# A change to a kernel

A Trainium2 kernel in raw Bass. Each change is traced through the code before it is run; then its result is given, and at the end why.

## The inputs

From the reference program:

~~~python
D_MODEL = 1024
BATCH = 1
SEQ = 256
DEPTH = 4
N_MIXERS = 3
CHUNK = 64
NORM_EPS = 1e-6
RET_HEADS = 4
RET_QK_DIM = D_MODEL // RET_HEADS
RET_V_DIM = 2 * D_MODEL // RET_HEADS
RET_IN = 2 * RET_HEADS * RET_QK_DIM + 2 * RET_HEADS * RET_V_DIM
ROPE_BASE = 10000.0
CONV_WIDTH = 31
GLA_HEADS = 4
GLA_K_DIM = D_MODEL // 2 // GLA_HEADS
GLA_V_DIM = D_MODEL // GLA_HEADS
GLA_IN = 2 * GLA_HEADS * GLA_K_DIM + 2 * GLA_HEADS * GLA_V_DIM
GLA_GATE_RANK = 16
GLA_GATE_NORMALIZER = 16.0
D_FF = 4 * D_MODEL
N_RET = (DEPTH + 2) // 3
N_CONV = (DEPTH + 1) // 3
N_GLA = DEPTH // 3
F32 = jnp.float32
DEPTH_2 = 2
HEAD_DIM = 64
N_A_LAYERS = DEPTH_2 // 2
N_B_LAYERS = DEPTH_2 - N_A_LAYERS
DIFF_HEADS = D_MODEL // (2 * HEAD_DIM)
DIL_GROUPS = ((128, 1), (512, 4), (2048, 16))
N_GROUPS = len(DIL_GROUPS)
DIL_HEADS = D_MODEL // HEAD_DIM
D_FF_2 = 4 * D_MODEL
ROPE_THETA = 10000.0
BLOCK = 128
LAM_STD = 0.1
EPS = 1e-6
_drawn_inputs = setup_inputs
def setup_inputs(seed=0):
    out = dict(first_inputs(seed))
    for name, value in second_inputs(seed + 1).items():
        if name != "x":
            out[name + "_2"] = value
    return out
def setup_inputs(seed=0):
    import zlib
    import numpy as np
    out = dict(_drawn_inputs(seed))
    spreads = {}
    factors = {'conv_ln_bias': 2.82,
     'a_norm_2': 7.752,
     'a_q_gain_2': 8.0,
     'a_k_gain_2': 8.0,
     'a_lam_q1_2': 8.0,
     'a_lam_k1_2': 8.0,
     'a_lam_q2_2': 54.464,
     'a_lam_k2_2': 43.608,
     'a_sub_gain_2': 8.0,
     'kv_norm_2': 8.0,
     'kv_k_gain_2': 8.0,
     'b_norm_2': 8.0,
     'b_q_gain_2': 8.0,
     'm_norm_2': 4.738}
    for name, (base, spread) in spreads.items():
        noise = np.random.default_rng([zlib.crc32(name.encode()), seed]).standard_normal(out[name].shape)
        drawn = base * np.exp(spread * noise) if base else spread * noise
        out[name] = jnp.asarray(drawn.astype(out[name].dtype))
    for name, factor in factors.items():
        out[name] = (out[name] * factor).astype(out[name].dtype)
    return out
~~~

## The kernel

This version passes the check below. Parts that the changes do not touch are left out, as marked.

~~~python
from contextlib import ExitStack
import numpy as np
import concourse.bass as bass
from concourse import mybir
F32 = mybir.dt.float32
F32R = mybir.dt.float32r
BF16 = mybir.dt.bfloat16
I32 = mybir.dt.int32
ALU = mybir.AluOpType
ACT = mybir.ActivationFunctionType
AX = mybir.AxisListType
NR = 4
# ... lines 13 to 15 left out
EPS = 1e-6
# ... lines 17 to 21 left out
class Event:
    def __init__(self, sem, keys):
        self.sem = sem
        self.value = {k: n + 1 for n, k in enumerate(keys)}
        assert len(self.value) == len(keys)
        self.n = 0
    def __getitem__(self, key):
        return self.sem, self.value[key]
    def tick(self, key):
        self.n += 1
        assert self.value[key] == self.n, (key, self.n)
        return self.sem
class Own:
    def __init__(self, sem):
        self.sem = sem
        self.n = 0
    def tick(self):
        self.n += 1
        return self.sem
    def now(self):
        return self.sem, self.n
class Loads:
    def __init__(self, sem):
        self.sem = sem
# ... lines 46 to 49 left out
def program(nc, d, out):
    with ExitStack() as ctx:
        def sb(name, shape, dt=F32):
            return ctx.enter_context(nc.sbuf_tensor(name, shape, dt))
        def sem(name):
            return ctx.enter_context(nc.semaphore(name))
# ... lines 56 to 59 left out
        U = sb("U", [128, 8, 2, 2, 128], F32R)
# ... lines 61 to 69 left out
        st = sb("st", [128, 256])
        AR = sb("AR", [128, NAR])
        PS = ctx.enter_context(nc.psum_tensor("PS", [128, 4096], F32))
        def bank(b, n=1):
            return PS[:, b * 512:(b + n) * 512]
        class Arena:
            at = 0
        def take(*shape):
            n = int(np.prod(shape))
            a = AR[:, Arena.at:Arena.at + n]
            Arena.at += n
            assert Arena.at <= NAR, Arena.at
            if len(shape) == 2:
                a = a.rearrange("p (a b) -> p a b", b=shape[1])
            elif len(shape) == 3:
                a = a.rearrange("p (a b c) -> p a b c", b=shape[1], c=shape[2])
            return a
# ... lines 87 to 183 left out
        NORMED = range(8)
# ... lines 185 to 201 left out
        for S in every:
# ... lines 203 to 214 left out
        pairs = [(S, tt) for S in every for tt in range(2)]
        SQ = Event(sem("s_h_squares"), pairs)
        normed = [(S, tt) for S in NORMED for tt in range(2)]
        YSQ = Event(sem("s_y_squares"), [k + (j,) for k in normed for j in (0, 1)])
        YG = Event(sem("s_y_gain"), [k + (j,) for k in normed for j in (1, 0)])
        HN = Event(sem("s_h"), [(S, tt, j) for S in range(1, 13) for tt in range(2) for j in range(2)])
        roots = []
        for S in every:
            roots.append((S, "r"))
            if S in RETS or S == GLA:
                roots += [(S, "o", hh) for hh in range(4)]
# ... lines 226 to 232 stand in the diff
                roots += [(S, "y", tt) for tt in range(2)]
        MS = Event(sem("s_mean_square"), roots)
        RT = Event(sem("s_root"), roots)
        R = Event(sem("s_r"), every)
        gemms = []
        for S in every:
# ... lines 239 to 249 left out
        for S in every:
            last_chunk[S, "y"] = first[S + 1] - 1
        for S in RETS:
# ... lines 253 to 256 left out
        for S, n_all in ((DIFF, 3), (DIL, 9)):
            for n in range(n_all):
# ... lines 259 to 265 stand in the diff
        ONES = Event(sem("s_ones"), [0])
        in_mlp = [(S, f) for S in MLPS for f in range(16)]
# ... lines 268 to 284 left out
        def place_ret():
# ... lines 286 to 304 left out
            p.posi = take(256).bitcast(I32)
# ... lines 306 to 362 left out
        def place_diff():
# ... lines 364 to 375 left out
            p.xs = [xn, take(2, 1024)]
            p.sm = [take(2, 384) for _ in range(3)]
# ... lines 378 to 384 stand in the diff
            p = Place()
            Arena.at = 0
# ... lines 387 to 420 left out
        RG = Event(sem("s_ret_gate"), [(S, n, tt) for S in RETS for n in (2, 3) for tt in range(2)])
# ... lines 422 to 427 left out
        RON = Event(sem("s_ret_o_normed"), by_rows)
# ... lines 429 to 461 left out
        LN_UNITS = ((0, 1, 0, 128), (0, 1, 128, 256), (1, 1, 0, 256), (2, 2, 0, 256), (4, 2, 0, 256), (6, 2, 0, 256))
# ... lines 463 to 485 left out
        GV = Event(sem("s_gla_vg"), [(n, tt) for n in range(3) for tt in range(2)])
# ... lines 487 to 503 left out
        hn = [(DIFF, 0), (DIFF, 1)] + [(DIL, n) for n in range(6)]
        s_qk_gain = [Loads(sem(f"s_qk_gain{i}")) for i in range(2)]
        QK_GAIN = {(DIFF, 1): s_qk_gain[1][3]}
        for n, k in enumerate([hn[0]] + hn[2:]):
            QK_GAIN[k] = s_qk_gain[0][3 * (n + 1)]
        hn2 = [k + (tt,) for k in hn for tt in range(2)]
        hn4 = [k + (j,) for k in hn for j in range(4)]
# ... lines 511 to 517 stand in the diff
        AV = Event(sem("s_diff_v"), [0, 1])
        LV = Event(sem("s_dil_v"), [(g, tt) for g in range(3) for tt in range(2)])
        ALAM = Event(sem("s_diff_lam_sum"), [0])
# ... lines 521 to 527 left out
        MASKED = Event(sem("s_masked"), [(DIFF, hp) for hp in range(8)] + [(DIL, hh, 0) for hh in range(16)])
# ... lines 529 to 531 left out
        PTURN = Event(sem("s_probs_turned"), heads)
        PCOPY = Event(sem("s_probs_copied"), heads)
        VALUE = Event(sem("s_values"), heads)
# ... lines 535 to 540 stand in the diff
        s_dil_mask = Loads(sem("s_dil_mask"))
        L_GROUPS = [("q", g) for g in range(3)] + [("k", g) for g in range(3)] + [("v", g) for g in range(3)]
        LRC = Event(sem("s_dil_sum_r"), range(16))
# ... lines 544 to 546 left out
        def u_ap(k, tt):
            return U[:, k, tt, 0, :], U[:, k, tt, 1, :]
        def pe_program(e):
            def group_a(i, k2, a_h, a_l, b, begins, ends):
                w_h, w_l = split_half(whi, i, k2), split_half(wlo, i, k2)
                runs = [(a_h, w_h, 0), (a_h, w_h, 1), (a_h, w_l, 0), (a_h, w_l, 1), (a_l, w_h, 0), (a_l, w_h, 1)]
                for n, (a, w, nb) in enumerate(runs):
                    mm = e.matmul(bank(b + nb), a, w[:, nb * 512:(nb + 1) * 512],
                                  start=(begins and n < 2), stop=(ends and n >= 4))
                return mm
            def gemm_a(key, i0, nk, ap, banks, fresh=None, free=((), ()), begins=True, ends=True, k_first=0, after=None,
                       entry=None, rows=(0, 1)):
                for c in range(nk // 2):
# ... lines 560 to 567 left out
                    for k2, tt in order:
# ... lines 569 to 582 left out
                        elif ends and k == nk - 1:
# ... lines 584 to 675 left out
            def gemm_up_two(S):
                i0 = first[S]
                def upper(f, s, tt):
                    e.wait_ge(*HI[i0 + f, s])
                    w, b = split_half(whi, i0 + f, s), up_bank(f) + s
                    o = PS[:, b * 512 + tt * 256:b * 512 + tt * 256 + 256]
                    for k in range(8):
                        if f == 0 and s == 0 and k % 2 == 0:
                            e.wait_ge(*UL[(S, "in"), tt, k // 2])
                        e.matmul(o, w[:, k, :], U[:, k, tt, :, :], start=(tt == 0 and k == 0), stop=False, skip_group_check=True)
                def lower(f, s):
                    e.wait_ge(*lo_cut(i0 + f, s))
                    w, b = split_half(wlo, i0 + f, s), up_bank(f) + s
                    o = bank(b).rearrange("p (t l n) -> p t l n", t=2, l=2)[:, :, 0, :]
                    for k in range(8):
                        mm = e.matmul(o, w[:, k, :], U[:, k, :, 0, :], start=False, stop=(k == 7), skip_group_check=True)
                    mm.then_inc(USED.tick((i0 + f, s)), 1)
# ... lines 693 to 730 left out
            def pe_ret(S):
# ... lines 732 to 737 left out
                def scores(hh):
                    e.wait_ge(*ROT[S, 4 + hh])
                    e.wait_ge(*(RPT[S, hh - 1] if hh else ROT[S, 7]))
                    for s in range(2):
                        for k in range(2):
                            mm = e.matmul(PS[:, 4 * 512 + s * 256:4 * 512 + s * 256 + 256],
                                          p.kT[:, 2 * hh + k, s * 128:(s + 1) * 128], p.qT[:, 2 * hh + k, :],
                                          start=(k == 0), stop=(k == 1))
                    mm.then_inc(RSC.tick((S, hh)), 1)
# ... lines 747 to 757 left out
                def turn(hh, jj):
# ... lines 759 to 804 left out
            def pe_conv(S):
# ... lines 806 to 836 left out
                def sums(u, n):
# ... lines 838 to 848 left out
                sums(6, 1).then_inc(CSUM.tick("all"), 1)
# ... lines 850 to 854 left out
            def pe_gla(S):
# ... lines 856 to 886 left out
                def gate_chunk(j, mid=None):
# ... lines 888 to 891 left out
                    for kk, tt in order:
                        if mid is not None and (kk, tt) == (2, 0):
                            mid()
                        e.wait_ge(*lo_cut(i, kk // 2))
# ... lines 896 to 902 left out
                        if tt == 1 and kk % 2 == 1:
                            mm.then_inc(USED.tick((i, kk // 2)), 1)
                        elif (kh, kk, tt) == (1, 3, 0):
                            mm.then_inc(TOP.tick((S, n)), 1)
                def states(hh):
# ... lines 908 to 928 left out
                    for dd in range(2):
                        for tt in range(2):
                            lo, o = hh * 256 + tt * 128, 7 * 512 + dd * 256 + tt * 128
# ... lines 932 to 949 left out
                def turn(hh):
                    b = g_turn_bank[hh]
                    e.wait_ge(*GOG[hh, 1])
                    e.wait_ge(*(GST[2], GPT[3], GST[3], GST[3])[hh])
                    for kk in range(2):
                        for tt in range(2):
                            o, k = b * 512 + kk * 256 + tt * 128, 2 * hh + kk
                            tr = e.transpose(PS[:, o:o + 128], xn[:, tt, k * 128:(k + 1) * 128], ident[:, :])
                    tr.then_inc(GTO.tick(hh), 1)
# ... lines 959 to 967 left out
                turn(0)
                values(2)
                states(3)
                gemm_a((S, "y"), c0 + 12, 2, u_ap, (0, 2), fresh=lambda k, tt: [GOL[0]], free=([GV[2, 1]], [GNO[2, 1], GST[3]]),
                       ends=False, entry=lambda: turn(1))
                values(3)
                turn(2)
                gemm_a((S, "y"), c0 + 13, 2, u_ap, (0, 2), fresh=lambda k, tt: [GOL[1]], begins=False, ends=False, k_first=2)
                turn(3)
                gemm_last(S, lambda k, tt: u_ap(4 + k, tt), lambda k, tt: [GOL[2 + k // 2]])
            def turn_heads(key, qs, free):
                for j in range(4):
                    for ev in free[j]:
                        e.wait_ge(*ev)
                    for kk in range(2):
                        for tt in range(2):
                            if j == 0 and kk == 0:
                                e.wait_ge(*HROT[key + (tt,)])
                            k = 2 * j + kk
                            o = (4 + j) * 512 + kk * 256 + tt * 128
                            tr = e.transpose(PS[:, o:o + 128], qs[:, tt, k * 128:(k + 1) * 128], ident[:, :])
                    tr.then_inc(HTT.tick(key + (j,)), 1)
            def pe_diff(S):
                p, c0 = PD, first[S]
                k0, k1 = (S, 0), (S, 1)
# ... lines 993 to 996 left out
                        turn_heads(k0, p.qs[0], [[]] * 4)
                gemm_a((S, 2), c0 + 8, 8, u_ap, (0, 2), free=([HCP[k1 + (0,)]], [HCP[k1 + (1,)]]), after=v_product,
# ... lines 999 to 1005 stand in the diff
                            mm = e.matmul(PS[:, b * 512 + lo:b * 512 + hi], p.T[0][po:po + 64, hp, t * 128:t * 128 + 128],
                                          p.T[1][po:po + 64, hp, 0:hi - lo], start=True, stop=True)
                            if t == 1:
# ... lines 1009 to 1016 stand in the diff
                def values(hp):
                    s, o = hp % 2, 7 * 512 + (hp % 2) * 256
# ... lines 1019 to 1024 stand in the diff
                    e.matmul(PS[:, o:o + 128], p.aT[:, s, 0:128], p.v[:, 0, hs], start=True, stop=True)
                    e.matmul(PS[:, o + 128:o + 256], p.aT[:, s, 128:256], p.v[:, 0, hs], start=True, stop=False)
                    e.matmul(PS[:, o + 128:o + 256], p.aT[:, s, 256:384], p.v[:, 1, hs],
                             start=False, stop=True).then_inc(VALUE.tick((S, hp)), 1)
                def turn(q):
                    e.wait_ge(*AOG[q])
# ... lines 1031 to 1037 stand in the diff
                    i = c0 + 12 + q
                    e.wait_ge(*lo_cut(i, k2))
                    e.wait_ge(*AOL[q])
                    for tt in range(2):
# ... lines 1042 to 1060 stand in the diff
                def read_out(n):
                    return [[(HCP[S, n, tt] if n < 6 else LV[n - 6, tt])] for tt in range(2)]
                def turn_kv():
                    e.wait_ge(*HTC[S, 0, 3])
# ... lines 1065 to 1067 left out
                def beside(n, c):
                    m = n - 2
                    if 0 <= m < 6 and c == (1 if m == 1 else 0):
                        if m == 0:
                            free = [[]] * 4
                        elif m == 1:
                            free = [[UL[(S, "kv"), j // 2, j % 2]] for j in range(4)]
                        else:
                            free = [[HTC[S, m - 1, j]] for j in range(4)]
# ... lines 1077 to 1084 left out
                def scores(hh):
                    hp, po = hh // 2, 64 * (hh % 2)
                    if hh == 0:
                        e.wait_ge(*HTC[S, 5, 3])
                    else:
                        e.wait_ge(*MASKED[S, hh - 1, 0])
                    for g in range(3):
                        e.matmul(PS[:, 2048 + g * 256:2048 + g * 256 + 256], p.q_all[po:po + 64, g, hp, 128:256], p.kT[g][po:po + 64, hp, :],
                                 start=True, stop=True)
                    for g in range(3):
                        mm = e.matmul(PS[:, 2816 + g * 128:2944 + g * 128], p.q_all[po:po + 64, g, hp, 0:128], p.kT[g][po:po + 64, hp, 0:128],
                                      start=True, stop=True)
                    mm.then_inc(SCORE.tick((S, hh, 0)), 1)
                def turn(hh):
                    pp = p.prb[hh % 3]
                    e.wait_ge(*LPR[hh, 1])
                    if hh == 0:
                        e.wait_ge(*LV[2, 1])
                    else:
                        e.wait_ge(*PCOPY[S, hh - 1])
                    for i in range(9):
                        tr = e.transpose(PS[:, i * 128:i * 128 + 128], pp[:, i * 128:(i + 1) * 128], ident[:, :])
                    tr.then_inc(PTURN.tick((S, hh)), 1)
                def values(hh):
# ... lines 1109 to 1111 left out
                    e.wait_ge(*PCOPY[S, hh])
# ... lines 1113 to 1157 left out
        def act_program(e):
            done = [0]
            def hi_half():
# ... lines 1161 to 1166 left out
                e.activation(split_half(whi, i, x), raw_halves(i)[x], ACT.Copy).then_inc(HI.tick((i, x)), 1)
# ... lines 1168 to 1170 left out
            def hi_of(i0, n):
                hi_to(i0 + n - 1 + NS)
            def root(key, tmp):
                e.wait_ge(*MS[key])
                e.activation(tmp, tmp, ACT.Sqrt).then_inc(RT.tick(key), 1)
# ... lines 1176 to 1202 left out
            def y_squares(S, tt, between=lambda: None):
                e.wait_ge(*(YSQ[S, 0, 1] if tt else SQ[S, 1]))
                e.wait_ge(*rows_done((S, "y"), tt))
# ... lines 1206 to 1213 left out
                e.wait_ge(*MS[S, "y", tt])
                e.activation(tmp, tmp, ACT.Sqrt, scale=st[:, 26 + tt:27 + tt] if S in MLPS else 1.0 / 1024,
                             bias=st[:, 201:202]).then_inc(RT.tick((S, "y", tt)), 1)
# ... lines 1217 to 1227 left out
            def act_mlp(S):
                for f in range(16):
# ... lines 1230 to 1234 left out
                    e.activation(m_t[f % 2].rearrange("p (s n) -> p s n", s=4), a[:, :, 1, :], ACT.Copy).then_inc(MT.tick((S, f)), 1)
# ... lines 1236 to 1254 left out
            def act_ret(S):
# ... lines 1256 to 1276 left out
                def gate(n):
                    for tt in range(2):
                        e.wait_ge(*R[S])
                        e.wait_ge(*rows_done((S, n), tt))
                        e.activation(p.g[:, tt, (n - 2) * 1024:(n - 1) * 1024], bank(2 * tt, 2), ACT.Silu,
                                     scale=st[:, 4 + tt:5 + tt]).then_inc(RG.tick((S, n, tt)), 1)
                def values(hh):
# ... lines 1284 to 1289 left out
                    for tt in range(2):
                        e.activation(p.o[hh][tt].rearrange("p a n -> p (a n)"), bank(5 + tt), ACT.Copy,
                                     scale=st[:, 20 + tt:21 + tt]).then_inc(RON.tick((S, hh, tt)), 1)
                def turn(hh, jj):
                    e.wait_ge(*RTO[S, hh, jj])
                    e.activation(p.oH[hh][:, 2 * jj:2 * jj + 2, :, :], bank(o_bank[hh % 2][jj]).rearrange("p (k t n) -> p k t n", k=2, t=2),
                                 ACT.Copy).then_inc(ROH.tick((S, hh, jj)), 1)
# ... lines 1297 to 1333 left out
            def act_conv(S):
# ... lines 1335 to 1379 left out
                e.activation(p.shift, PS[:, 5 * 512:5 * 512 + 256], ACT.Copy, scale=1.0 / 384).then_inc(CSH.tick(0), 1)
# ... lines 1381 to 1391 left out
                e.activation(p.dm, PS[:, 6 * 512:6 * 512 + 256], ACT.Copy, scale=1.0 / 1024).then_inc(CDM.tick(0), 1)
                e.wait_ge(*MS[S, "ln"])
                e.activation(p.rsd, p.rsd, ACT.Sqrt, bias=st[:, 201:202]).then_inc(RT.tick((S, "ln")), 1)
                e.activation(st[:, 200:201], ones[:, 0:1], ACT.Silu)
                for q, (k, n, lo, hi) in enumerate(LN_UNITS):
                    e.wait_ge(*CNRM[q])
                    for c in range(k, k + n):
                        ins = e.activation(p.acc[:, c, lo:hi], p.acc[:, c, lo:hi], ACT.Silu, bias=p.pc[:, c, 35:36],
                                           scale=p.pc[:, c, 34:35])
                    ins.then_inc(CSILU.tick(q), 1)
                    e.wait_ge(*CSILU[q])
                    e.activation(U[:, k:k + n, lo // 128:hi // 128, 0, :],
                                 p.acc[:, k:k + n, lo:hi].rearrange("p k (t n) -> p k t n", n=128),
                                 ACT.Copy).then_inc(CH_.tick(q), 1)
# ... lines 1406 to 1408 left out
            def act_gla(S):
# ... lines 1410 to 1412 left out
                e.activation(p.w1H, p.w1, ACT.Copy).then_inc(GW.tick(0), 1)
                def exps():
                    for dd in range(2):
                        e.wait_ge(*GLP[dd])
                        e.activation(p.ta[dd], bank(6 - 2 * dd, 2), ACT.Abs).then_inc(act_own.tick(), 1)
                    for dd in range(2):
                        e.wait_ge(*act_own.now())
                        e.activation(p.ta[dd], p.ta[dd], ACT.Exp, scale=-1.0).then_inc(act_own.tick(), 1)
                def logs():
                    e.wait_ge(*act_own.now())
                    for dd in range(2):
                        e.activation(p.ta[dd], p.ta[dd], ACT.Ln, bias=1.0).then_inc(GLN.tick(dd), 1)
                def decays(dd):
# ... lines 1426 to 1429 left out
                    e.activation(p.ta[dd], p.cum[dd], ACT.Exp, scale=1.0 / 16).then_inc(GEXP.tick((dd, "q")), 1)
                    e.wait_ge(*GEXP[dd, "q"])
                    e.activation(p.cum[dd], p.cum[dd], ACT.Exp, scale=-1.0 / 16).then_inc(GEXP.tick((dd, "k")), 1)
                def ends(dd):
                    for tt in range(2):
                        e.wait_ge(*GTE[dd, tt])
                        e.activation(p.keT[dd][:, tt, :], bank(6 - 2 * dd + tt), ACT.Copy).then_inc(GKE.tick((dd, tt)), 1)
                def read_v():
                    e.wait_ge(*R[S])
                    for tt in range(2):
                        e.wait_ge(*rows_done((S, 0), tt))
                        e.activation(p.v[:, tt, :], bank(2 * tt, 2), ACT.Copy, scale=st[:, 4 + tt:5 + tt]).then_inc(GV.tick((0, tt)), 1)
                def read_g(n):
                    e.wait_ge(*GQD[1])
                    for tt in range(2):
                        e.wait_ge(*rows_done((S, n), tt))
                        e.activation(p.g[:, tt, (n - 1) * 512:n * 512], bank(tt), ACT.Silu,
                                     scale=st[:, 4 + tt:5 + tt]).then_inc(GV.tick((n, tt)), 1)
# ... lines 1448 to 1455 left out
                def turn(hh):
                    e.wait_ge(*GTO[hh])
                    e.activation(U[:, 2 * hh:2 * hh + 2, :, 0, :], bank(g_turn_bank[hh]).rearrange("p (k t n) -> p k t n", k=2, t=2),
                                 ACT.Copy).then_inc(GOH.tick(hh), 1)
                hi_of(c0 + 1, 1)
                e.wait_ge(*ROWR[S])
                e.activation(p.rb, PS[:, 7 * 512:7 * 512 + 256], ACT.Copy).then_inc(RCOPY.tick(S), 1)
# ... lines 1463 to 1481 left out
                turn(0)
                values(2)
                hi_of(c0 + 12, 1)
                turn(1)
                hi_of(c0 + 13, 1)
                values(3)
                turn(2)
                turn(3)
# ... lines 1490 to 1492 left out
            def head_read(key, qs):
                S = key[0]
                e.wait_ge(*R[S])
                for tt in range(2):
                    e.wait_ge(*rows_done(key, tt))
                    e.activation(qs[:, tt, :], bank(2 * tt, 2), ACT.Copy, scale=st[:, 4 + tt:5 + tt]).then_inc(HCP.tick(key + (tt,)), 1)
# ... lines 1499 to 1502 left out
            def turn_heads(key, dst):
                for j in range(4):
                    e.wait_ge(*HTT[key + (j,)])
                    e.activation(dst[:, 2 * j:2 * j + 2, :], bank(4 + j).rearrange("p (k n) -> p k n", k=2),
                                 ACT.Copy).then_inc(HTC.tick(key + (j,)), 1)
            def act_diff(S):
# ... lines 1509 to 1512 left out
                for n in range(2):
# ... lines 1514 to 1518 left out
                    root(key, st[:, 64:96])
                    hi_of(c0 + 4 * n + 6, 1)
# ... lines 1521 to 1526 stand in the diff
                        for s, (lo, hi) in enumerate(((0, 128), (128, 384))):
                            if c == 0:
                                e.wait_ge(*MAXED[S, hp, s])
                            a = p.sm[hp % 3][:, c, lo:hi]
                            e.activation(a, a, ACT.Exp, bias=p.mx[:, hp % 3, s, c:c + 1],
                                         accum_out=p.sums[:, hp % 4, 2 * c + s:2 * c + s + 1]).then_inc(EXPED.tick((S, hp, c, s)), 1)
                def probs(hp):
                    e.wait_ge(*PTURN[S, hp])
                    if hp >= 2:
                        e.wait_ge(*VALUE[S, hp - 2])
                    e.activation(p.aT[:, hp % 2, :], PS[:, 6 * 512:6 * 512 + 384], ACT.Copy).then_inc(PCOPY.tick((S, hp)), 1)
                def output(q):
                    e.wait_ge(*VALUE[S, 2 * q + 1])
                    a = PS[:, 7 * 512:8 * 512].rearrange("p (s t n) -> p s t n", s=2, t=2)
                    x = xn[:, :, 2 * q * 128:2 * q * 128 + 256].rearrange("p t (s n) -> p s t n", s=2)
                    e.activation(x, a, ACT.Copy).then_inc(AO.tick(q), 1)
                    e.wait_ge(*AO[q])
# ... lines 1544 to 1572 stand in the diff
            def act_dil(S):
                p, c0 = PL, first[S]
                hi_of(c0, 4)
                for n in range(9):
                    m = n - 1
                    if n:
# ... lines 1579 to 1586 left out
                        if m < 6:
                            root((S, m), st[:, 64:96])
# ... lines 1589 to 1597 left out
                    else:
                        for tt in range(2):
                            e.wait_ge(*rows_done((S, n), tt))
                            e.activation(p.v[n - 6][:, tt, :], bank(2 * tt, 2), ACT.Copy,
                                         scale=st[:, 4 + tt:5 + tt]).then_inc(LV.tick((n - 6, tt)), 1)
                def softmax(hh):
                    sm = p.prb[hh % 3]
                    for s, (lo, hi) in enumerate(((0, 768), (768, 1152))):
                        e.wait_ge(*MAXED[S, hh, 0, s])
                        e.activation(sm[:, lo:hi], sm[:, lo:hi], ACT.Exp,
                                     bias=st[:, 128 + 2 * (hh % 3) + s:129 + 2 * (hh % 3) + s],
                                     accum_out=st[:, 136 + 2 * (hh % 3) + s:137 + 2 * (hh % 3) + s]).then_inc(EXPED.tick((S, hh, 0, s)), 1)
                def evacuate(hh):
                    b, po, hp = 3 + 4 * (hh % 2), 64 * (hh % 2), hh // 2
                    e.wait_ge(*VALUE[S, hh])
                    e.activation(U[po:po + 64, hp, :, 0, :],
                                 PS[po:po + 64, b * 512:b * 512 + 256].rearrange("p (t n) -> p t n", t=2), ACT.Copy).then_inc(LOH.tick(hh), 1)
                def turn(hh):
                    e.wait_ge(*PTURN[S, hh])
                    if hh >= 2:
                        e.wait_ge(*VALUE[S, hh - 2])
                    e.activation(p.pTs[hh % 2], PS[:, 0:1152], ACT.Copy).then_inc(PCOPY.tick((S, hh)), 1)
# ... lines 1620 to 1651 left out
        def dve_program(e):
# ... lines 1653 to 1663 left out
            def lo_of(i0, n):
                lo_to(i0 + n - 1 + NS)
            def own(ins):
                ins.then_inc(dve_own.tick(), 1)
            def settle():
                e.wait_ge(*dve_own.now())
            def root(key, ss, inv, tmp, dst):
                e.tensor_scalar(tmp, ss, inv, EPS, ALU.mult, ALU.add).then_inc(MS.tick(key), 1)
                e.wait_ge(*RT[key])
                return e.reciprocal(dst, tmp)
# ... lines 1674 to 1688 left out
            def root_of_h(S):
                e.wait_ge(*SQ[S, 1])
                root((S, "r"), st[:, 0:2], 1.0 / 1024, st[:, 2:4], st[:, 4:6]).then_inc(R.tick(S), 1)
            def rows_of_r(S, dg):
                e.wait_ge(*R[S])
# ... lines 1694 to 1696 left out
            def y_gain(S, tt, j):
                c = slice(512 * j, 512 * j + 512)
                if j == 1:
                    e.wait_ge(*rows_done((S, "y"), tt))
# ... lines 1701 to 1703 left out
                e.tensor_tensor(xn[:, tt, c], bank(2 * tt + j), gring[:, S % 2, c], ALU.mult).then_inc(YG.tick((S, tt, j)), 1)
            def add_normed(S, tt):
                r, tmp = st[:, 12 + tt:13 + tt], st[:, 22 + tt:23 + tt]
                e.wait_ge(*YSQ[S, tt, 1])
                e.tensor_tensor(tmp, st[:, 8 + 2 * tt:9 + 2 * tt], st[:, 9 + 2 * tt:10 + 2 * tt], ALU.add).then_inc(MS.tick((S, "y", tt)), 1)
                e.wait_ge(*RT[S, "y", tt])
# ... lines 1710 to 1719 left out
            def add_plain(S, tt):
                e.wait_ge(*rows_done((S, "y"), tt))
# ... lines 1722 to 1813 left out
            def dve_ret(S):
# ... lines 1815 to 1869 left out
                def probs(hh):
                    e.wait_ge(*RSC[S, hh])
                    e.wait_ge(*DEC[S, hh])
                    if hh >= 2:
                        e.wait_ge(*RAV[S, hh - 2, 1])
                    e.scalar_tensor_tensor(p.PT[:, hh % 2, :], bank(4), 1.0 / 16, p.dec[:, hh, :],
                                           ALU.mult, ALU.mult).then_inc(RPT.tick((S, hh)), 1)
# ... lines 1877 to 1885 left out
                def turn(hh, jj):
                    e.wait_ge(*ROH[S, hh, jj])
                    e.tensor_tensor(p.oL[hh][:, 2 * jj:2 * jj + 2, :, :],
                                    bank(o_bank[hh % 2][jj]).rearrange("p (k t n) -> p k t n", k=2, t=2),
                                    p.oH[hh][:, 2 * jj:2 * jj + 2, :, :].bitcast(F32), ALU.subtract).then_inc(ROL.tick((S, hh, jj)), 1)
# ... lines 1891 to 1936 left out
            def dve_conv(S):
# ... lines 1938 to 1943 left out
                def sums(c):
# ... lines 1945 to 2047 left out
                def scale(q):
                    k, n, lo, hi = LN_UNITS[q]
# ... lines 2050 to 2052 left out
                def lower(q):
                    k, n, lo, hi = LN_UNITS[q]
                    e.wait_ge(*CH_[q])
                    e.tensor_tensor(U[:, k:k + n, lo // 128:hi // 128, 1, :], p.acc[:, k:k + n, lo:hi].rearrange("p k (t n) -> p k t n", n=128),
                                    U[:, k:k + n, lo // 128:hi // 128, 0, :].bitcast(F32), ALU.subtract).then_inc(CL_.tick(q), 1)
# ... lines 2058 to 2078 left out
            def dve_gla(S):
# ... lines 2080 to 2104 left out
                def sums(dd):
# ... lines 2106 to 2123 left out
                def scores(hh):
# ... lines 2125 to 2159 left out
                def mean(hh):
                    e.wait_ge(*GSQ[hh])
                    e.tensor_scalar(st[:, 18:20], st[:, 16:18], 1.0 / 256, EPS, ALU.mult, ALU.add).then_inc(MS.tick((S, "o", hh)), 1)
                def values(hh):
                    e.wait_ge(*RT[S, "o", hh])
# ... lines 2165 to 2172 left out
                def turn(hh):
                    e.wait_ge(*GOH[hh])
                    e.tensor_tensor(U[:, 2 * hh:2 * hh + 2, :, 1, :], bank(g_turn_bank[hh]).rearrange("p (k t n) -> p k t n", k=2, t=2),
                                    U[:, 2 * hh:2 * hh + 2, :, 0, :].bitcast(F32), ALU.subtract).then_inc(GOL.tick(hh), 1)
# ... lines 2177 to 2234 left out
            def head_mean(key):
                settle()
                e.tensor_scalar(st[:, 64:96], st[:, 32:64], 1.0 / 64, EPS, ALU.mult, ALU.add).then_inc(MS.tick(key), 1)
            def head_root(key):
                e.wait_ge(*RT[key])
# ... lines 2240 to 2275 left out
            def dve_diff(S):
# ... lines 2277 to 2291 left out
                own(e.tensor_scalar(p.subg, p.subg, 0.8, None, ALU.mult))
                lo_of(c0, 4)
# ... lines 2294 to 2302 stand in the diff
                        e.wait_ge(*s_diff_par["mask"][1])
                    if hp >= 3:
# ... lines 2305 to 2307 left out
                    e.tensor_tensor(sm, PS[:, 4 * 512:6 * 512].rearrange("p (c n) -> p c n", c=2)[:, :, 0:384],
                                    p.mask.unsqueeze(1).to_broadcast([128, 2, 384]), ALU.add).then_inc(MASKED.tick((S, hp)), 1)
                    e.wait_ge(*MASKED[S, hp])
                    for s, (lo, hi) in enumerate(((0, 128), (128, 384))):
                        e.tensor_reduce(p.mx[:, hp % 3, s, :], sm[:, :, lo:hi], AX.X, ALU.max, negate=True).then_inc(MAXED.tick((S, hp, s)), 1)
                def combined(hp):
                    sm, z = p.sm[hp % 3], p.sums[:, hp % 4, :]
                    e.wait_ge(*EXPED[S, hp, 1, 1])
                    own(e.reciprocal(z[:, 4:6], z[:, 2:4]))
                    settle()
                    own(e.scalar_tensor_tensor(z[:, 6:8], z[:, 0:2], p.lams[:, 5:6], z[:, 4:6], ALU.mult, ALU.mult))
                    settle()
# ... lines 2320 to 2336 stand in the diff
                            x = xn[:, tt, k * 128:(k + 1) * 128]
                            ins = e.scalar_tensor_tensor(x, x, n[:, 12 + 2 * s + tt:13 + 2 * s + tt], p.subg, ALU.mult, ALU.mult)
# ... lines 2339 to 2358 stand in the diff
                seam(S)
            def dve_dil(S):
                p, c0 = PL, first[S]
                lo_of(c0, 4)
                for n in range(9):
# ... lines 2364 to 2366 left out
                    elif n:
# ... lines 2368 to 2379 left out
                def softmax(hh):
# ... lines 2381 to 2385 left out
                    e.tensor_tensor(sm, PS[:, 2048:3200], p.mask, ALU.add).then_inc(MASKED.tick((S, hh, 0)), 1)
                    e.wait_ge(*MASKED[S, hh, 0])
                    for s, (lo, hi) in enumerate(((0, 768), (768, 1152))):
                        e.tensor_reduce(st[:, 128 + 2 * (hh % 3) + s:129 + 2 * (hh % 3) + s], sm[:, lo:hi], AX.X, ALU.max,
                                        negate=True).then_inc(MAXED.tick((S, hh, 0, s)), 1)
                    e.wait_ge(*EXPED[S, hh, 0, 1])
                    e.reciprocal(st[:, so + 8:so + 10], st[:, so:so + 2]).then_inc(LRC.tick(hh), 1)
                def evacuate(hh):
                    b, po, hp = 3 + 4 * (hh % 2), 64 * (hh % 2), hh // 2
                    e.wait_ge(*LOH[hh])
                    e.tensor_tensor(U[po:po + 64, hp, :, 1, :],
                                    PS[po:po + 64, b * 512:b * 512 + 256].rearrange("p (t n) -> p t n", t=2),
                                    U[po:po + 64, hp, :, 0, :].bitcast(F32), ALU.subtract).then_inc(LOL.tick(hh), 1)
# ... lines 2399 to 2429 left out
        def pool_program(e):
# ... lines 2431 to 2458 left out
            def pool_conv(S):
# ... lines 2460 to 2469 left out
                def product(jt):
                    c = ON_POOL
                    e.tensor_scalar(p.pt_tmp[:, jt % 2, :], p.hc[:, c, jt:jt + 256], p.pc[:, c, jt:jt + 1], None,
                                    ALU.mult).then_inc(pool_own.tick(), 1)
# ... lines 2474 to 2477 left out
                e.tensor_scalar(acc, p.hc[:, c, 0:256], p.pc[:, c, 0:1], p.pc[:, c, 33:34], ALU.mult, ALU.add).then_inc(pool_own.tick(), 1)
                product(1)
                at = pool_own.now()
                for jt in range(1, 31):
# ... lines 2482 to 2485 left out
                    if jt < 30:
                        ins.then_inc(pool_own.tick(), 1)
                        at = pool_own.now()
# ... lines 2489 to 2521 left out
            def pool_diff(S):
# ... lines 2523 to 2528 left out
                    load(p.lamr[:, i, :], d[n][0].partition_broadcast(128), par["lam"])
                load(p.subg, d["a_sub_gain_2"][0].partition_broadcast(128), par["sub"])
# ... lines 2531 to 2536 stand in the diff
                for a in range(2):
                    load(p.ct[:, a, :, :], d["rope2"][a].rearrange("(t p) n -> p t n", p=128), s_rope2[S])
# ... lines 2539 to 2544 left out
                for hh in range(16):
# ... lines 2546 to 2548 left out
                    for s, (lo, hi) in enumerate(((0, 768), (768, 1152))):
                        e.tensor_scalar(sm[:, lo:hi], sm[:, lo:hi], st[:, so + 8 + s:so + 9 + s], None,
# ... lines 2551 to 2567 left out
        def sp_program(e):
            def load_chunk(i):
# ... lines 2570 to 2574 left out
                elif kind == "b":
                    e.dma_start(raw[:, r, :].rearrange("p (t n) -> p t n", t=8), src).then_inc(s_raw[r].sem, 16)
                elif kind == "d":
# ... lines 2578 to 2664 left out
~~~

## The check

Each version is built for the chip and then run in the instruction-level simulator with its race detector on. The run must end, and the outputs must be finite and agree with the reference within bounds. A version can fail by a data race, a semaphore race, a deadlock, NaN or inf, wrong values, a read of memory that it has not written, or a refusal by the build. The simulator fills memory that was never written with NaN and refuses most reads of bytes that still belong to an earlier tile.

## Change 1, to the kernel above

~~~diff
--- before.py
+++ after.py
@@ -226,7 +226,7 @@
             if S == CONV:
                 roots.append((S, "ln"))
             if S == DIFF:
-                roots += [(S, 0), (S, 1)] + [(S, "o", q) for q in range(4)]
+                roots += [(S, 0), (S, 1), (S, "o")]
             if S == DIL:
                 roots += [(S, n) for n in range(6)]
             if S not in PLAIN:
@@ -259,7 +259,6 @@
                 last_chunk[S, n] = first[S] + 4 * n + 3
         def rows_done(key, tt):
             return TOP[key] if tt == 0 else USED[last_chunk[key], 1]
-        pe_own = Own(sem("s_pe_own"))
         act_own = Own(sem("s_act_own"))
         dve_own = Own(sem("s_dve_own"))
         pool_own = Own(sem("s_pool_own"))
@@ -378,7 +377,7 @@
             p.aT = take(2, 384)
             p.mx = take(3, 2, 2)
             p.sums = take(4, 8)
-            p.nrm = take(2, 16)
+            p.nrm = take(4, 20)
             p.sq = p.qs[0][:, 0, 0:512]
             return p
         def place_dil():
@@ -511,7 +510,6 @@
         HTAB = Event(sem("s_head_tables"), hn)
         HCP = Event(sem("s_head_copied"), hn2)
         HSQ = Event(sem("s_head_squares"), hn2)
-        HR = Event(sem("s_head_r"), hn)
         HROT = Event(sem("s_head_rotated"), hn2)
         HTT = Event(sem("s_head_turned"), hn4)
         HTC = Event(sem("s_head_turned_copied"), hn4)
@@ -535,6 +533,9 @@
         AO = Event(sem("s_diff_o"), range(4))
         AOS = Event(sem("s_diff_o_squares"), range(4))
         AOG = Event(sem("s_diff_o_normed"), range(4))
+        a_turn_bank = (0, 6, 6, 6)
+        AMS = Event(sem("s_diff_o_mean"), range(3))
+        ART = Event(sem("s_diff_o_root"), range(3))
         ATO = Event(sem("s_diff_o_turned"), range(4))
         AOH = Event(sem("s_diff_o_hi"), range(4))
         AOL = Event(sem("s_diff_o_lo"), range(4))
@@ -999,7 +1000,7 @@
                        entry=lambda: None)
                 turn_heads(k1, p.qs[1], [[HTC[k0 + (j,)]] for j in range(4)])
                 def scores(hp):
-                    e.wait_ge(*(MASKED[S, hp - 1] if hp else HTC[k1 + (3,)]))
+                    e.wait_ge(*(MASKED[S, hp - 1] if hp else HTC[k1 + (1,)]))
                     for lo, hi, t in ((0, 128, 0), (128, 384, 1)):
                         for c in range(2):
                             b, po = 4 + c, 64 * c
@@ -1009,8 +1010,9 @@
                                 mm.then_inc(SCORE.tick((S, hp, c)), 1)
                 def turn_probs(hp):
                     e.wait_ge(*APR[hp])
-                    if hp:
-                        e.wait_ge(*PCOPY[S, hp - 1])
+                    e.wait_ge(*(PCOPY[S, hp - 1] if hp else HTC[k1 + (2,)]))
+                    if hp in (5, 7):
+                        e.wait_ge(*AOL[hp // 2 - 1])
                     for i in range(3):
                         tr = e.transpose(PS[:, 6 * 512 + i * 128:6 * 512 + i * 128 + 128], p.sm[hp % 3][:, 0, i * 128:(i + 1) * 128], ident[:, :])
                     tr.then_inc(PTURN.tick((S, hp)), 1)
@@ -1019,6 +1021,7 @@
                     e.wait_ge(*PCOPY[S, hp])
                     if hp == 0:
                         e.wait_ge(*AV[1])
+                        e.wait_ge(*HTC[k1 + (3,)])
                     elif s == 0:
                         e.wait_ge(*AO[hp // 2 - 1])
                     hs = slice(hp * 128, hp * 128 + 128)
@@ -1031,7 +1034,7 @@
                     e.wait_ge(*PCOPY[S, min(2 * q + 2, 7)])
                     for kk in range(2):
                         for tt in range(2):
-                            o, k = 6 * 512 + kk * 256 + tt * 128, 2 * q + kk
+                            o, k = a_turn_bank[q] * 512 + kk * 256 + tt * 128, 2 * q + kk
                             tr = e.transpose(PS[:, o:o + 128], xn[:, tt, k * 128:(k + 1) * 128], ident[:, :])
                     tr.then_inc(ATO.tick(q), 1)
                 def out_half(q, k2):
@@ -1042,19 +1045,30 @@
                         a_h, a_l = u_ap(2 * q + k2, tt)
                         mm = group_a(i, k2, a_h, a_l, 2 * tt, (q, k2) == (0, 0), False)
                     mm.then_inc(USED.tick((i, k2)), 1)
-                scores(0)
-                scores(1)
-                for hp in range(8):
-                    if hp < 6:
-                        scores(hp + 2)
+                def head(hp):
                     turn_probs(hp)
                     values(hp)
-                    if hp in (4, 6):
-                        out_half(hp // 2 - 2, 1)
-                    if hp in (2, 4, 6):
-                        turn(hp // 2 - 1)
-                    if hp in (3, 5):
-                        out_half(hp // 2 - 1, 0)
+                for hp in range(3):
+                    scores(hp)
+                for hp in range(2):
+                    head(hp)
+                    scores(hp + 3)
+                head(2)
+                scores(5)
+                turn(0)
+                head(3)
+                out_half(0, 0)
+                scores(6)
+                head(4)
+                scores(7)
+                turn(1)
+                out_half(0, 1)
+                head(5)
+                out_half(1, 0)
+                head(6)
+                turn(2)
+                out_half(1, 1)
+                head(7)
                 gemm_last(S, lambda k, tt: u_ap(4 + k, tt), lambda k, tt: [AOL[2 + k // 2]], between=lambda: turn(3))
             def pe_dil(S):
                 p, c0 = PL, first[S]
@@ -1521,6 +1535,10 @@
                     if n == 1:
                         turn_heads((S, 0), p.T[0])
                     hi_of(c0 + 4 * n + 7, 1)
+                for tt in range(2):
+                    e.wait_ge(*R[S])
+                    e.wait_ge(*rows_done((S, 2), tt))
+                    e.activation(p.v[:, tt, :], bank(2 * tt, 2), ACT.Copy, scale=st[:, 4 + tt:5 + tt]).then_inc(AV.tick(tt), 1)
                 turn_heads((S, 1), p.T[1])
                 def exps(hp):
                     for c in range(2):
@@ -1544,29 +1562,20 @@
                     e.activation(p.sq.rearrange("p (s t n) -> p s t n", s=2, t=2), x, ACT.Square).then_inc(AOS.tick(q), 1)
                 def upper(q):
                     e.wait_ge(*ATO[q])
-                    e.activation(U[:, 2 * q:2 * q + 2, :, 0, :], bank(6).rearrange("p (k t n) -> p k t n", k=2, t=2),
+                    e.activation(U[:, 2 * q:2 * q + 2, :, 0, :], bank(a_turn_bank[q]).rearrange("p (k t n) -> p k t n", k=2, t=2),
                                  ACT.Copy).then_inc(AOH.tick(q), 1)
-                hi_of(c0 + 12, 1)
                 exps(0)
                 for hp in range(8):
-                    q = hp // 2
-                    if hp % 2 == 0:
-                        probs(hp)
-                        if q:
-                            root((S, "o", q - 1), p.nrm[:, (q - 1) % 2, 8:12])
+                    if hp < 7:
                         exps(hp + 1)
-                        if q:
-                            upper(q - 1)
-                        if hp == 6:
-                            hi_of(c0 + 14, 1)
-                    else:
-                        if hp < 7:
-                            exps(hp + 1)
-                        probs(hp)
-                        output(q)
-                        if hp == 5:
-                            hi_of(c0 + 13, 1)
-                root((S, "o", 3), p.nrm[:, 1, 8:12])
+                    probs(hp)
+                    if hp % 2 == 1:
+                        output(hp // 2)
+                    elif hp:
+                        upper(hp // 2 - 1)
+                    if hp in (1, 5, 6):
+                        hi_of(c0 + {1: 12, 5: 13, 6: 14}[hp], 1)
+                root((S, "o"), p.nrm[:, 3, 8:12])
                 upper(3)
                 hi_to(first[S + 1])
                 seam(S)
@@ -2294,9 +2303,6 @@
                 settle()
                 for n in range(2):
                     head_work((S, n), p.qs[n], p.xs[n], p.tabs[n], c0 + 4 * n + 4)
-                for tt in range(2):
-                    e.wait_ge(*rows_done((S, 2), tt))
-                    e.tensor_scalar(p.v[:, tt, :], bank(2 * tt, 2), st[:, 4 + tt:5 + tt], None, ALU.mult).then_inc(AV.tick(tt), 1)
                 def masked(hp):
                     sm = p.sm[hp % 3]
                     if hp == 0:
@@ -2320,17 +2326,22 @@
                     for s, (lo, hi) in enumerate(((0, 128), (128, 384))):
                         ins = e.scalar_tensor_tensor(sm[:, 0, lo:hi], sm[:, 1, lo:hi], z[:, 6 + s:7 + s], sm[:, 0, lo:hi], ALU.mult, ALU.add)
                     ins.then_inc(APR.tick(hp), 1)
-                def normed(q):
-                    n, z = p.nrm[:, q % 2, :], p.sums[:, 2 * (q % 2):2 * (q % 2) + 2, 0:2]
-                    pairs = lambda lo: n[:, lo:lo + 4].rearrange("p (s t) -> p s t", s=2)
-                    own(e.scalar_tensor_tensor(pairs(0), z, EPS, z, ALU.mult, ALU.mult))
+                def mean(q):
+                    n, z = p.nrm[:, q, :], p.sums[:, 2 * (q % 2):2 * (q % 2) + 2, 0:2]
+                    own(e.scalar_tensor_tensor(n[:, 0:4].rearrange("p (s t) -> p s t", s=2), z, EPS, z, ALU.mult, ALU.mult))
                     e.wait_ge(*AOS[q])
                     own(e.tensor_reduce(n[:, 4:8], p.sq.rearrange("p (s n) -> p s n", n=128), AX.X, ALU.add))
                     settle()
-                    e.scalar_tensor_tensor(n[:, 8:12], n[:, 4:8], 1.0 / 128, n[:, 0:4], ALU.mult, ALU.add).then_inc(MS.tick((S, "o", q)), 1)
-                    e.wait_ge(*RT[S, "o", q])
-                    own(e.reciprocal(n[:, 12:16], n[:, 8:12]))
-                    settle()
+                    e.scalar_tensor_tensor(n[:, 8:12], n[:, 4:8], 1.0 / 128, n[:, 0:4],
+                                           ALU.mult, ALU.add).then_inc(AMS.tick(q) if q < 3 else MS.tick((S, "o")), 1)
+                def normed(q):
+                    n = p.nrm[:, q, :]
+                    if q < 3:
+                        e.wait_ge(*ART[q])
+                    else:
+                        e.wait_ge(*RT[S, "o"])
+                        own(e.reciprocal(n[:, 12:16], n[:, 8:12]))
+                        settle()
                     for s in range(2):
                         for tt in range(2):
                             k = 2 * q + s
@@ -2339,20 +2350,37 @@
                     ins.then_inc(AOG.tick(q), 1)
                 def lower(q):
                     e.wait_ge(*AOH[q])
-                    e.tensor_tensor(U[:, 2 * q:2 * q + 2, :, 1, :], bank(6).rearrange("p (k t n) -> p k t n", k=2, t=2),
+                    e.tensor_tensor(U[:, 2 * q:2 * q + 2, :, 1, :], bank(a_turn_bank[q]).rearrange("p (k t n) -> p k t n", k=2, t=2),
                                     U[:, 2 * q:2 * q + 2, :, 0, :].bitcast(F32), ALU.subtract).then_inc(AOL.tick(q), 1)
                 masked(0)
-                for hp in range(8):
-                    if hp < 7:
-                        masked(hp + 1)
-                    if hp in (3, 5, 7):
-                        lower(hp // 2 - 1)
-                    combined(hp)
-                    if hp in (2, 4, 6):
-                        normed(hp // 2 - 1)
-                    if hp in (3, 6):
-                        lo_of(c0 + (12 if hp == 3 else 13), 1)
+                masked(1)
+                combined(0)
+                masked(2)
+                combined(1)
+                masked(3)
+                mean(0)
+                combined(2)
+                masked(4)
+                normed(0)
+                combined(3)
+                lower(0)
+                masked(5)
+                lo_of(c0 + 12, 1)
+                mean(1)
+                combined(4)
+                masked(6)
+                normed(1)
+                combined(5)
+                lower(1)
+                masked(7)
+                mean(2)
+                combined(6)
+                lo_of(c0 + 13, 1)
+                normed(2)
+                combined(7)
+                lower(2)
                 lo_of(c0 + 14, 1)
+                mean(3)
                 normed(3)
                 lower(3)
                 lo_to(first[S + 1])
@@ -2531,6 +2559,24 @@
                 head_gain(p.gb[0], d["a_q_gain_2"][0])
                 head_gain(p.gb[1], d["a_k_gain_2"][0], 1)
                 seam(S - 1)
+                def step(ins):
+                    ins.then_inc(pool_own.tick(), 1)
+                    e.wait_ge(*pool_own.now())
+                def root(q):
+                    n = p.nrm[:, q, :]
+                    x, y, t = n[:, 8:12], n[:, 12:16], n[:, 16:20]
+                    e.wait_ge(*AMS[q])
+                    step(e.tensor_scalar(y.bitcast(I32), x.bitcast(I32), -0.5, 1597463007.0, ALU.mult, ALU.add))
+                    for i in range(4):
+                        step(e.tensor_tensor(t, y, y, ALU.mult))
+                        step(e.tensor_tensor(t, t, x, ALU.mult))
+                        step(e.tensor_scalar(t, t, -0.5, 1.5, ALU.mult, ALU.add))
+                        ins = e.tensor_tensor(y, y, t, ALU.mult)
+                        if i < 3:
+                            step(ins)
+                    ins.then_inc(ART.tick(q), 1)
+                for q in range(3):
+                    root(q)
             def pool_dil(S):
                 p = PL
                 e.wait_ge(*stage_before(S))
~~~

### Trace

1. The diff in order:
 - `roots`: four DIFF keys become one, `(S, "o")`.
 - `pe_own` and `HR` are removed; `AMS` and `ART` are added, so the semaphore count stays level.
 - `p.nrm`: 32 floats become 80, or 192 bytes more per partition.
 - `a_turn_bank = (0, 6, 6, 6)` moves turn 0 to bank 0.
 - PE: `scores(0)` waits HTC 1, `turn_probs(0)` HTC 2, `values(0)` HTC 3. `turn_probs` 5 and 7 wait AOL 1 and 2. The head order is new.
 - ACT: it copies `p.v`, and the loop is new.
 - DVE: the V copy is gone, `normed` is split into `mean` and `normed`, and the order is new.
 - Pool: inverse roots for q 0..2.

2. Event order. `tick` asserts key order. MS and RT for DIFF go (S,0), (S,1), (S,"o"), and `mean(3)` and the last ACT `root` tick the third once each. AMS ticks 0,1,2 in DVE order, and ART 0,1,2 in Pool order. No printed line uses HR or `pe_own`; parts of the head code are left out, so a hidden use cannot be excluded. The arena total cannot be formed, and its growth is small.

3. Do the scores start too early? `turn_heads(k1)` fills banks 4..7, and ACT empties them in j order. `scores(0)` writes banks 4 and 5, and HTC 1 covers both. It reads `T[1][.., 0, ..]`, written by j=0. Heads 2 and 3 need j=1, which is also covered. Head 4 needs j=2; `scores(4)` comes after `head(0)`, whose `turn_probs` waited HTC 2 and whose `values` waited HTC 3. Bank 6 is first reused under HTC 2 and bank 7 under HTC 3. Closed by those three waits.

4. V on ACT. `rows_done((S, 2), tt)` precedes each copy of banks 0..3. PE issues that gemm before `turn_heads(k1)`, and its bank release is HCP, ticked earlier by ACT, so no cycle forms. `values(0)` waits AV[1]. The arena placement of `p.v` is in left-out lines; `take` hands out successive pieces, so nothing printed shows an overlap.

5. Bank 0 for turn 0. The transposes follow `values(0)`, hence AV[1], so V has been read. ACT `upper(0)` reads under ATO[0], and DVE `lower(0)` under AOH[0]. `out_half(0,0)` starts accumulation in bank 0 only after AOL[0]. That wait stands before its matmuls and orders both readers.

6. Bank 6. Turn 1 waits PCOPY[4], then `turn_probs(5)` waits AOL[1]. Turn 2 waits PCOPY[6], then `turn_probs(7)` waits AOL[2]. Turn 3 waits PCOPY[7], after which no head is left. Head 6 follows head 5 and waits PCOPY[5]. Every writer finds the bank read out.

7. Is there a cycle in the first trips? DVE runs m0, m1, c0, m2, c1, m3, mean0. PE runs s0, s1, s2, h0, s3, h1, s4. ACT runs exps0, exps1, probs0, exps2, probs1, output0. c0 needs exps0, which needs m0. m2 needs s2, issued before h0. h0 needs c0 and probs0, and probs0 needs only exps1 ahead of it. m3 needs s3, after h0. mean0 needs output0, which needs VALUE 1 from h1, which needs c1. All progress.

8. Middle trip. DVE n0 needs ART0, from mean0 through Pool. PE h2, s5, t0: s5 needs m4, which is before n0. ACT: exps3, probs2, upper0, which needs t0. c3 needs exps3, issued before upper0. low0 needs upper0, then m5 needs s5, already issued. mean1 needs output1, from h3, from c3. c4 needs exps4 in ACT trip 3. s6 needs m5, m6 needs s6, and s7 needs m6. t1 follows s7 and needs n1, directly after m6. ACT upper1 waits for t1, and exps5 was issued before it, so c5 can finish. low1 gives AOL[1], and h5 runs.

9. Last trips. m7 needs s7. mean2 needs output2 from h5. c6 needs exps6. n2 needs ART2, t2 needs AOG2 and PCOPY[6]; upper2 follows; c7 needs exps7, issued at ACT trip 6 before probs6; low2 needs upper2; h7 needs c7 and low2. mean3 needs output3 after h7, and the last root, n3, t3, upper3, low3 follow in line.

10. Weight ring. `hi_to` itself is left out. Reading `hi_of(c0 + 12, 1)` as needing use of chunk c0+11 fits its older place before all heads. Then hi 13 needs `out_half(0,1)`, issued before h5, and ACT calls it after output2. Hi 14 needs `out_half(1,1)`, which follows t2, while ACT has already done probs6 and upper2. DVE lo 12, 13 and 14 come after the matching hi calls can finish: lo 13 precedes n2 but needs only output2 and the half 0,1. USED ticks go (12,0), (12,1), (13,0), (13,1), in key order. No cycle.

11. Shared slots. `exps(4)` rewrites sums slot 0, last read by mean0; it waits MAXED 4 from m4, after mean0 settled. `exps(6)` rewrites slot 2 after m6, which follows mean1. For `p.sq`, output1 waits VALUE 3, hence APR 3, after mean0's settled reduce; output2 is behind c5 and mean1, output3 behind c7 and mean2. The `sm` slot of m3 has s3 behind h0, which turned head 0; m5, m6 and m7 have the same distance. `mx` of head hp-3 was read before c(hp-3), already waited. `nrm` has one row per q.

12. Pool operands are all in SBUF, not PSUM, which the Trainium skill's GPSIMD Engine Reference requires. The same page warns that consecutive Pool instructions are no barrier; every dependent pair here has a `pool_own` wait, and the final write ticks ART. The next `root(q)` touches another row.

13. Pool values. For x = 1 the bits are 1065353216; times -0.5 plus 1597463007 gives about 1064786399, inside int32. Computing in fp32 rounds the constant by tens of units, a relative seed change near 1e-5. A seed off by about 3.4% goes to about 2e-3, 5e-6, then fp32 level in three steps, and the code runs four. x holds a mean square plus EPS times z squared, so it is positive. `normed` for q < 3 reads columns 12:16 as the inverse root, and q = 3 still takes the reciprocal. Whether the build accepts int32 data with fractional immediates on Pool rests on the Trainium skill's general statement that ordinary elementwise work there computes in fp32; no rule found refuses it.

14. Pool delay. The roots stand after all DIFF loads and `seam(S - 1)`, and wait only on `mean(q)`. Those means depend on nothing Pool issues later in the printed lines. Pool's last access ends before `normed(2)` through ART[2].

15. Weighing: no fault was found. The riskiest access is turn 0 into bank 0 under the new output accumulation, closed by AV[1] before it and `e.wait_ge(*AOL[q])` after it; next is the bit-trick root, closed by four refinements. What remains is the left-out lines and the int32 operand form. The forecast is a pass.

Verdict before the run: it passes the check (chance of passing: 83 in 100).

### Result

The version passed the check. It also gave the right result on a Trainium2 chip.

## Why change 1 passed

A near version failed with a data race:

~~~text
PsumBankConflict: PSUM bank conflict (core 0): Activation READ(PS) and the earlier PE WRITE(PS) both use PSUM bank 6, partitions 0-31, and nothing orders them: the earlier instruction is PE instruction #7565 and engine Activation is only synchronized with PE instructions through #7562.
Prior Instruction I-10057 :  PE Matmult out=[dt.float32@PS_set+3328:[[4096, 128], [1, 128]]] in=[dt.float32@ident_set:[[128, 128], [1, 128]], dt.float32@AR_set+14344:[[21900, 128], [1, 128]]] start_tensor_calc=True stop_tensor_calc=True is_transpose=True tile_size=(128, 128) tile_position=(0, 0)  update:S[s_probs_turned]++1
[cut]
~~~

From that version to this one (the hunks that bear on the fault; one other is left out):

~~~diff
--- before.py
+++ after.py
@@ -534,4 +534,5 @@
         AOS = Event(sem("s_diff_o_squares"), range(4))
         AOG = Event(sem("s_diff_o_normed"), range(4))
+        a_turn_bank = (0, 6, 6, 6)
         AMS = Event(sem("s_diff_o_mean"), range(3))
         ART = Event(sem("s_diff_o_root"), range(3))
@@ -1011,4 +1012,6 @@
                     e.wait_ge(*APR[hp])
                     e.wait_ge(*(PCOPY[S, hp - 1] if hp else HTC[k1 + (2,)]))
+                    if hp in (5, 7):
+                        e.wait_ge(*AOL[hp // 2 - 1])
                     for i in range(3):
                         tr = e.transpose(PS[:, 6 * 512 + i * 128:6 * 512 + i * 128 + 128], p.sm[hp % 3][:, 0, i * 128:(i + 1) * 128], ident[:, :])
@@ -1032,5 +1035,5 @@
                     for kk in range(2):
                         for tt in range(2):
-                            o, k = 6 * 512 + kk * 256 + tt * 128, 2 * q + kk
+                            o, k = a_turn_bank[q] * 512 + kk * 256 + tt * 128, 2 * q + kk
                             tr = e.transpose(PS[:, o:o + 128], xn[:, tt, k * 128:(k + 1) * 128], ident[:, :])
                     tr.then_inc(ATO.tick(q), 1)
@@ -1560,5 +1563,5 @@
                 def upper(q):
                     e.wait_ge(*ATO[q])
-                    e.activation(U[:, 2 * q:2 * q + 2, :, 0, :], bank(6).rearrange("p (k t n) -> p k t n", k=2, t=2),
+                    e.activation(U[:, 2 * q:2 * q + 2, :, 0, :], bank(a_turn_bank[q]).rearrange("p (k t n) -> p k t n", k=2, t=2),
                                  ACT.Copy).then_inc(AOH.tick(q), 1)
                 exps(0)
@@ -2348,5 +2351,5 @@
                 def lower(q):
                     e.wait_ge(*AOH[q])
-                    e.tensor_tensor(U[:, 2 * q:2 * q + 2, :, 1, :], bank(6).rearrange("p (k t n) -> p k t n", k=2, t=2),
+                    e.tensor_tensor(U[:, 2 * q:2 * q + 2, :, 1, :], bank(a_turn_bank[q]).rearrange("p (k t n) -> p k t n", k=2, t=2),
                                     U[:, 2 * q:2 * q + 2, :, 0, :].bitcast(F32), ALU.subtract).then_inc(AOL.tick(q), 1)
                 masked(0)
~~~

PSUM bank 6 carries both the probability transposes and the output transposes. ACT and DVE must finish reading an output turn before the next `turn_probs` writes there. ACT issues `upper(hp // 2 - 1)` after `probs(hp)`, so the wait of `turn_probs(hp + 1)` on `PCOPY[S, hp]` does not cover that read.

The near version had neither `a_turn_bank` nor the `AOL` wait. Its message shows a transpose that updates `s_probs_turned` at PS+3328, which is 6 * 512 + 256, the third tile of `turn_probs`. ACT was synchronized through PE #7562 and the write is #7565, three transposes later. That fits a `turn` whose last transpose ticks `ATO`, followed at once by a head. The ACT access is likely `upper(0)` beside `turn_probs(3)`: `APR[3]` comes from `combined(3)`, which precedes `lower(0)`. The message names neither q nor hp.

In this version turn 0 uses bank 0. `AV[1]`, waited in `values(0)`, puts the V reads before it, and `e.wait_ge(*AOL[q])` in `out_half` puts both of its readers before the accumulation. Turns 1, 2 and 3 stay in bank 6. The first two are closed by `e.wait_ge(*AOL[hp // 2 - 1])` for hp 5 and 7, and no head follows turn 3.

The deciding rule, that two engines may not use one bank and quadrant unordered, is in the message and in the Trainium skill's PSUM page.

The trace in hindsight. The forecast was right. Steps 5 and 6 decided it: they cover bank 0 by `AV[1]` and `AOL[0]`, and bank 6 by `AOL[1]`, `AOL[2]` and the `PCOPY` waits. If the near version's fault is turn 0 beside `turn_probs(3)`, the move to bank 0 removes it, and step 5 checks that move; step 6 closes the same kind of hazard for turns 1 and 2. Step 15 ranked the bank 0 access as the riskiest, and it is ordered. Step 10 rested on a guess about the left-out `hi_to`, step 4 on the unseen placement of `p.v`, and step 2 on unseen head code. The result settles those for the build and simulator, and also the doubt in step 13 about fractional immediates on int32 data in a Pool instruction; the chip run gave the right result too.

To carry over. When a reordering puts a second kind of transpose into a PSUM bank between the regular ones, check that the next writer waits for the last reader of the inserted one, not only for the copy of the previous regular one.
